# A change to a kernel

A Trainium2 kernel in Tile. Each change is traced through the code before it is run; then its result is given, and at the end why.

## The inputs

From the reference program:

~~~python
D_MODEL = 1024
BATCH = 1
SEQ = 512
DEPTH = 1
GRID_W = 64
CTX_LEN = 256
N_MOD = 6
EPS = 1e-6
NEG_INF = -1e30
D_MIX = D_MODEL
NA_HEAD_DIM = 64
D_NA = D_MIX // 2
NA_HEADS = D_NA // NA_HEAD_DIM
NA_WIN_H = 8
NA_WIN_W = 16
RPB_H = 2 * NA_WIN_H - 1
RPB_W = 2 * NA_WIN_W - 1
D_HY = D_MIX // 4
HY_ORDER = 2
HY_SHORT = 3
HY_EMB = 33
HY_FILT = 64
HY_FAST_DECAY = 0.3
HY_SLOW_DECAY = 1.5
HY_TARGET = 1e-2
D_CF = D_MIX - D_NA - D_HY
CF_KERNEL = 31
D_IN = 3 * D_NA + (HY_ORDER + 1) * D_HY + 2 * D_CF
N_EXPERTS = 16
EC_CAPACITY = 2
EXPERT_FF = 2 * D_MODEL
kernel_name = 'hybrid_na_hyena_conformer_ecmoe_dit'
~~~

The reference program's inputs, by name, type and shape:

~~~text
x: float32 [1, 512, 1024]
c: float32 [1, 1024]
ctx: float32 [1, 256, 1024]
c_ctx: float32 [1024]
w_mod: float32 [1, 1024, 6144]
b_mod: float32 [1, 6144]
norm1_g: float32 [1, 1024]
norm2_g: float32 [1, 1024]
w_in: float32 [1, 1024, 2816]
na_rpb: float32 [1, 8, 15, 31]
hy_short_w: float32 [1, 3, 768]
hy_short_b: float32 [1, 768]
hy_filt_w1: float32 [1, 33, 64]
hy_filt_b1: float32 [1, 64]
hy_filt_freq: float32 [1, 64]
hy_filt_w2: float32 [1, 64, 64]
hy_filt_b2: float32 [1, 64]
hy_filt_w3: float32 [1, 64, 1024]
hy_bias_d: float32 [1, 2, 256]
cf_dw_w: float32 [1, 31, 256]
cf_dw_b: float32 [1, 256]
cf_ln_g: float32 [1, 256]
cf_ln_b: float32 [1, 256]
w_out: float32 [1, 1024, 1024]
router_w: float32 [1, 1024, 16]
expert_w1: float32 [1, 16, 1024, 2048]
expert_w3: float32 [1, 16, 1024, 2048]
expert_w2: float32 [1, 16, 2048, 1024]
final_norm_g: float32 [1024]
~~~

## The kernel

This version passes the check below. Parts that the changes do not touch are left out, as marked.

~~~python
import math
from collections import deque
from contextlib import ExitStack
import concourse.bass as bass
import concourse.tile as tile
from concourse import mybir
from concourse._compat import with_exitstack
FT = mybir.dt.float32
FR = mybir.dt.float32r
I32 = mybir.dt.int32
U32 = mybir.dt.uint32
AF = mybir.ActivationFunctionType
OP = mybir.AluOpType
AX = mybir.AxisListType
PSUM = bass.MemoryType.PSUM
DRAM = bass.MemoryType.DRAM
D = 1024
S = 512
NCTX = 256
E = 16
CAP = 64
FF = 2048
EPS = 1e-6
NU = 21
RPBW = 63
P1 = {}
# ... lines 27 to 29 left out
    P1[_name] = slice(_n, _n + _w)
    _n += _w
P1N = _n
C1 = {}
_n = 0
for _name, _w in (("id", 128), ("e0", 128), ("e32", 128), ("e2", 128), ("sel", 384), ("mask", 96)):
    C1[_name] = slice(_n, _n + _w)
    _n += _w
C1N = _n
KB = [0, 8, 24, 32]
TYPE = [0, 1, 1, 2]
OFF = [15, 7, -1]
@with_exitstack
def hybrid_kernel(ctx: ExitStack, tc: tile.TileContext, a, out: bass.AP):
    nc = tc.nc
    ctx.enter_context(tc.manual_schedule())
    small = ctx.enter_context(tc.tile_pool(name="small", bufs=1))
    big = ctx.enter_context(tc.tile_pool(name="big", bufs=NU))
    work = ctx.enter_context(tc.tile_pool(name="work", bufs=6))
    psum = ctx.enter_context(tc.tile_pool(name="psum", bufs=2, space=PSUM))
    dram = ctx.enter_context(tc.tile_pool(name="dram", bufs=1, space=DRAM))
    used = [0]
    ready = {}
    limit = [6]
    trace = []
    def U(name, dt=FT):
        used[0] += 1
        trace.append((name, used[0], len(ready)))
        assert used[0] <= NU, (name, trace[-60:])
        return big.tile([128, 2048], dt, name=name, tag="U")
    loads = deque()
    def pump(keep=0):
        while loads and used[0] < NU - keep and len(ready) < limit[0]:
            loads.popleft()()
    def free(k=1, keep=0):
        used[0] -= k
        pump(keep)
    def free_only(k=1):
        used[0] -= k
    def psA(name="psA"):
        return psum.tile([128, 512], FT, name=name, tag="A", bufs=4)
    def psT(name="psT"):
        return psum.tile([128, 512], FT, name=name, tag="T", bufs=2)
    def psY(name="psY"):
        return psum.tile([128, 512], FT, name=name, tag="Y", bufs=2)
    def W(name="w", dt=FT):
        return work.tile([128, 514], dt, name=name, tag="w")[:, 0:512]
    mm = nc.tensor.matmul
    alt = [0]
    def copy(out_, in_):
        alt[0] ^= 1
        if alt[0]:
            nc.scalar.activation(out_, in_, AF.Copy)
        else:
            nc.vector.tensor_copy(out_, in_)
    p1 = small.tile([128, P1N], FT, name="p1")
    nc.scalar.dma_start(p1, a["p1"])
    c1 = small.tile([128, C1N], FT, name="c1")
    nc.scalar.dma_start(c1, a["c1"])
    ident = c1[:, C1["id"]]
    bmod = small.tile([32, 512], FT, name="bmod", tag="s2")
    nc.scalar.dma_start(bmod, a["bmod"])
    eps = small.tile([128, 1], FT, name="eps")
    nc.vector.memset(eps, EPS)
    ones = small.tile([128, 128], FT, name="ones")
    nc.vector.memset(ones, 1.0 / 256.0)
    iota = small.tile([128, 512], FT, name="iota")
    nc.gpsimd.iota(iota.rearrange("p (c r) -> p c r", r=8), pattern=[[1, 64], [64, 8]], base=0,
                   channel_multiplier=0, allow_small_or_imprecise_dtypes=True)
    g1bc = small.tile([128, D], FT, name="g1bc")
    g2h = small.tile([128, 512], FT, name="g2h")
    A1 = small.tile([128, 2, 8], FT, name="A1")
    B1 = small.tile([128, 2, 8], FT, name="B1")
    A2 = small.tile([128, 8], FT, name="A2")
    B2 = small.tile([128, 8], FT, name="B2")
    def small_t(name, n, dt=FT, bufs=4):
        return work.tile([128, n], dt, name=name, tag=name, bufs=bufs)
    def rsqrt_mean(dst, ss, n):
        v = small_t("rv", n)
        t = small_t("rt", n)
        y = small_t("ry", n, I32)
        nc.vector.tensor_scalar(v, ss, 1.0 / D, EPS, op0=OP.mult, op1=OP.add)
        nc.vector.tensor_scalar(y, v.bitcast(I32), -0.5, 1597463007.0, op0=OP.mult, op1=OP.add)
        yf = y.bitcast(FT)
        for i in range(3):
            nc.vector.tensor_mul(t, yf, yf)
            nc.vector.tensor_mul(t, t, v)
            nc.vector.tensor_scalar(t, t, -0.5, 1.5, op0=OP.mult, op1=OP.add)
            nc.vector.tensor_mul(dst if i == 2 else yf, yf, t)
    x = a["x"].rearrange("(r c) d -> c r d", r=8)
    o_rows = out.rearrange("(r c) d -> c r d", r=8)
    def load(key, src, view=lambda t: t):
        def go():
            t = U("ld")
            nc.sync.dma_start(view(t), src)
            ready[key] = t
        loads.append(go)
    def take(key):
        while key not in ready:
            assert loads and used[0] < NU, key
            loads.popleft()()
        return ready.pop(key)
    def load_x(tag, i):
        def go():
            t = U("ld")
            for h in range(2):
                b = 2 * i + h
                nc.sync.dma_start(t[:, h * D:(h + 1) * D], x[16 * b:16 * b + 16])
            ready[tag, i] = t
        loads.append(go)
    v512 = lambda t: t.rearrange("p (k n) -> p k n", n=512)
    load_x("x", 0)
    load_x("x", 1)
    def load_dz():
        t = U("ld")
        nc.sync.dma_start(t[:, :1024].rearrange("p (j n) -> p j n", n=256),
                          a["decay"].rearrange("(j p) n -> p j n", p=128))
        nc.sync.dma_start(t[0:33, 1024:1536], a["zt"])
        nc.sync.dma_start(t[0:1, 1536:2048], a["drow"])
        ready["dz"] = t
    loads.append(load_dz)
    def load_w3():
        t = U("ld")
        nc.sync.dma_start(t[0:64, :1024], a["fw3"])
        ready["fw3"] = t
    loads.append(load_w3)
    load("dc", a["dftc"].rearrange("(j p) f -> p j f", p=128), v512)
    load("ds", a["dfts"].rearrange("(j p) f -> p j f", p=128), v512)
    def load_wm(g, k):
        load(("wm", g, k), a["w_mod"][k * 128:(k + 1) * 128, g * 2048:(g + 1) * 2048])
    def load_win(c, u):
        n, c0 = CH[c]
        w_in = a["w_in"][:, c0:c0 + n]
        kk = 2048 // n
        load(("win", c, u), w_in[u * kk * 128:(u + 1) * kk * 128].rearrange("(k p) n -> p k n", p=128),
             lambda t: t.rearrange("p (k n) -> p k n", n=n))
    CH = {"cf": (512, 2304), "hy0": (512, 1536), "hy1": (256, 2048), "q": (512, 0), "k": (512, 512), "v": (512, 1024)}
# ... lines 167 to 170 left out
    for k in range(8):
        load_wm(1, k)
        if k == 5:
            load_win("hy0", 0)
    for k in range(8):
        load_wm(2, k)
        if k == 2:
            load_win("hy0", 1)
        if k == 6:
            load_win("hy1", 0)
    load("wf", a["wf"].rearrange("(j p) m f -> p j (m f)", p=128), lambda t: t.rearrange("p (j n) -> p j n", n=1024))
    load("wi", a["wi"].rearrange("(j p) m t -> p j (m t)", p=128), v512)
    load_win("q", 0)
    load_win("q", 1)
# ... lines 185 to 190 left out
    def load_g(i):
        def go():
            t = U("ld")
            for h in range(4):
                src = bass.AP(tensor=rp.tensor, offset=rp.offset + (4 * i + h) * 15 * RPBW,
                              ap=[[1, 16], [RPBW, 8], [1, 7 * RPBW + 48]])
                nc.gpsimd.dma_start(t[:, h * 512:h * 512 + 7 * RPBW + 48], src)
            ready["g", i] = t
        loads.append(go)
# ... lines 200 to 206 left out
    for e in range(E):
        for k in range(8):
            load(("w1", e, k), a["w1"][e, k * 128:(k + 1) * 128, :])
            load(("w3", e, k), a["w3"][e, k * 128:(k + 1) * 128, :])
        for j in range(8):
            load(("w2", e, j), a["w2"][e, j * 256:(j + 1) * 256].rearrange("(k p) n -> p k n", p=128),
                 lambda t: t.rearrange("p (k n) -> p k n", n=1024))
    def norm_rows(src, n, dst, ss, name):
        for i in range(n):
            nc.scalar.activation(dst[i], src[i], AF.Square, accum_out=ss[:, i:i + 1])
        rs = small.tile([128, n], FT, name=name)
        rsqrt_mean(rs, ss[:, :n], n)
        for i in range(n):
            nc.vector.tensor_scalar(dst[i], src[i], rs[:, i:i + 1], None, op0=OP.mult)
    xa = [take(("x", 0)), take(("x", 1))]
    ss = small.tile([128, 4], FT, name="ssx")
    xn = [U("xn0"), U("xn1")]
    pump(8)
    half = lambda t, i: t[:, i * D:(i + 1) * D]
    norm_rows([half(xa[b // 2], b % 2) for b in range(4)], 4, [half(xn[b // 2], b % 2) for b in range(4)], ss, "rsx")
    free_only(2)
    hr = [U("hr0"), U("hr1")]
    def transpose_rows(src, n, dst, ncol):
        for i in range(n):
            for k4 in range(2):
                p = psT("pT")
                for k in range(4):
                    nc.tensor.transpose(p[:, k * 128:(k + 1) * 128],
                                        src[i][:, (4 * k4 + k) * 128:(4 * k4 + k + 1) * 128], ident)
                copy(dst(k4)[:, :, i * 128:(i + 1) * 128], p.rearrange("p (k n) -> p k n", n=128))
    transpose_rows([half(xn[b // 2], b % 2) for b in range(4)], 4, lambda k4: v512(hr[k4]), 512)
    free_only(2)
    sc2 = small.tile([128, 2, 8], FT, name="sc2")
    nc.scalar.activation(sc2.rearrange("p v k -> p (v k)"), p1[:, 0:16], AF.Silu)
    SC = small.tile([128, 8, 32], FT, name="SC")
    nc.vector.tensor_copy(SC.rearrange("p k (v n) -> p v k n", v=2),
# ... lines 243 to 247 left out
    TWO_PI = 2 * math.pi
    C_HI = 6.28125
    C_MID = float(int((TWO_PI - C_HI) * 2 ** 21)) / 2 ** 21
    C_LO = TWO_PI - C_HI - C_MID
    MAGIC = 12582912.0
    def filt_layer(dst, w, rhs, b):
        ps = psA("pF")
        mm(ps[0:64], w, rhs, start=True, stop=True)
        arg = W("arg")
        n = W("nper")
        nc.vector.tensor_scalar(arg[0:64], ps[0:64], b, ffr, op0=OP.add, op1=OP.mult)
        nc.vector.tensor_scalar(n[0:64], arg[0:64], 1.0 / TWO_PI, MAGIC, op0=OP.mult, op1=OP.add)
        nc.vector.tensor_scalar(n[0:64], n[0:64], MAGIC, None, op0=OP.subtract)
        for cst in (C_HI, C_MID, C_LO):
            nc.vector.scalar_tensor_tensor(arg[0:64], n[0:64], -cst, arg[0:64], op0=OP.mult, op1=OP.add)
        nc.vector.tensor_scalar(arg[0:64], arg[0:64], 3.1415925, -3.1415925, op0=OP.min, op1=OP.max)
        nc.scalar.activation(dst, arg[0:64], AF.Sin)
# ... lines 265 to 287 left out
    K = [U("K0"), U("K1")]
    for f in range(4):
        for ri, (mat, rhs) in enumerate(((dc, sm), (ds, df))):
# ... lines 291 to 293 left out
            for o in range(2):
                copy(K[o][:, (2 * f + ri) * 256:(2 * f + ri + 1) * 256], ps[:, o * 256:(o + 1) * 256])
    free_only(4)
    pump(8)
    def adaln(g):
        ps = psY("pM")
        for k in range(8):
            w = take(("wm", g, k))
            for j in range(4):
                mm(ps[32 * j:32 * j + 32], SC[:, k, :], w[:, j * 512:(j + 1) * 512], start=(k == 0), stop=False)
            free_only(1)
            pump(ADA_KEEP[g])
            yield
        sel = c1[0:32, C1["sel"]].rearrange("p (j m) -> p j m", m=32)
        for j in range(4):
            mm(ps[32 * j:32 * j + 32], sel[:, 4 * g + j, :], bmod, start=False, stop=True)
        row = W("mrow")
        nc.scalar.activation(row, ps, AF.Copy)
        yield
        p = psT("pT")
        for blk in range(4):
            nc.tensor.transpose(p[:, blk * 128:(blk + 1) * 128], row[:, blk * 128:(blk + 1) * 128], ident)
        mT = work.tile([128, 4, 8], FT, name="mT", tag="mT", bufs=2)
        nc.vector.tensor_copy(mT, p.rearrange("p (b c n) -> p b c n", b=4, n=16)[:, :, :, 0])
        m4 = mT.rearrange("p b (j v) -> p j v b", v=2)
        def ab(dst, j, v, gain):
            d = dst.rearrange("p (j b) -> p j b", j=2)
            if gain is None:
                nc.vector.tensor_copy(d, m4[:, j:j + 2, v])
            else:
                nc.vector.scalar_tensor_tensor(d, m4[:, j:j + 2, v], 1.0, gain.rearrange("p (j b) -> p j b", j=2),
                                               op0=OP.add, op1=OP.mult)
        def bcast(dst, m):
            q = psY("pB")
            mm(q, m, row, start=True, stop=True)
            copy(dst, q)
        if g == 0:
            for v in range(2):
                ab(B1[:, v], 0, v, None)
                ab(A1[:, v], 2, v, p1[:, P1["n1"]])
        elif g == 1:
            bcast(g1bc[:, 0:512], c1[:, C1["e0"]])
            bcast(g1bc[:, 512:1024], c1[:, C1["e32"]])
            ab(B2, 2, 0, None)
        else:
            ab(A2, 0, 0, p1[:, P1["n2"]])
            bcast(g2h, c1[:, C1["e2"]])
        yield
    ADA_KEEP = [8, 9, 6]
    for _ in adaln(0):
        pass
    def modulate_split(src, n, v, name):
        nu = (8 * n) // 2048
        hi = [U(name + "h", FR) for _ in range(nu)]
        lo = [U(name + "l", FR) for _ in range(nu)]
        per = 2048 // n
        at = lambda t, k: t[k // per].rearrange("p (k n) -> p k n", n=n)[:, k % per]
        for k in range(8):
            nc.vector.tensor_scalar(src(k), src(k), A1[:, v, k:k + 1], B1[:, v, k:k + 1], op0=OP.mult, op1=OP.add)
            nc.scalar.activation(at(hi, k), src(k), AF.Copy)
            nc.vector.tensor_sub(at(lo, k), src(k), at(hi, k).bitcast(FT))
        return (lambda k: at(hi, k)), (lambda k: at(lo, k))
    hh, hl = modulate_split(lambda k: v512(hr[k // 4])[:, k % 4], 512, 0, "h")
    free_only(2)
    pump(6)
    def split(raw, keep):
        hi = U("wh", FR)
        lo = U("wl", FR)
        for i in range(4):
            s = slice(i * 512, (i + 1) * 512)
            nc.scalar.activation(hi[:, s], raw[:, s], AF.Copy)
            nc.gpsimd.tensor_sub(lo[:, s], raw[:, s], hi[:, s].bitcast(FT))
        free(1, keep)
        return hi, lo
    def mm3(ps, l, r, start, stop):
        mm(ps, l[0], r[0], start=start, stop=False)
        mm(ps, l[0], r[1], start=False, stop=False)
        mm(ps, l[1], r[0], start=False, stop=stop)
    mixT = {}
# ... lines 373 to 375 left out
    yc = [v512(ycv)[:, i] for i in range(2)]
    tr = lambda t: t.rearrange("p (r c) -> p c r", r=8)
    cr = lambda t: t.rearrange("p (c r) -> p c r", r=8)
# ... lines 379 to 383 left out
    def evac_cf(m, ps):
        if m >= 2:
            sig[m - 2] = W("sig")
            nc.scalar.activation(sig[m - 2], ps, AF.Sigmoid)
        else:
            nc.vector.tensor_mul(tr(glt[m][:, 15:527]), cr(ps), cr(sig[m]))
    def conv_cf():
        for i in range(2):
            nc.vector.tensor_scalar(yc[i], glt[i][:, 0:512], cw[:, i, 0:1],
                                    p1[:, P1["cb"].start + i:P1["cb"].start + i + 1], op0=OP.mult, op1=OP.add)
            for j in range(1, 31):
                nc.vector.scalar_tensor_tensor(yc[i], glt[i][:, j:j + 512], cw[:, i, j:j + 1], yc[i],
                                               op0=OP.mult, op1=OP.add)
                if j % 2 == 0:
                    yield
    def ln_cf():
        ps = psY("pL")
# ... lines 401 to 408 left out
        ps = psY("pL")
# ... lines 410 to 412 left out
        rs = W("rs")
        nc.scalar.activation(sd, ps, AF.Sqrt, bias=eps)
        nc.vector.reciprocal(rs, sd)
        mixT[1] = U("mixT1")
        for i in range(2):
            nc.vector.tensor_mul(yc[i], yc[i], rs)
            nc.scalar.activation(cr(v512(mixT[1])[:, 2 + i]), tr(yc[i]), AF.Silu,
                                 scale=p1[:, P1["lg"].start + i:P1["lg"].start + i + 1],
                                 bias=p1[:, P1["lb"].start + i:P1["lb"].start + i + 1])
        free_only(2)
        yield
    sw = p1[:, P1["sw"]].rearrange("p (i k) -> p i k", i=6)
    hx = [None, None, None]
    def evac_hy(i, ps):
# ... lines 427 to 430 left out
        u = work.tile([128, 514], FT, name="u", tag="w")
# ... lines 432 to 439 left out
    def hyena():
# ... lines 441 to 444 left out
        for o in range(2):
# ... lines 446 to 461 left out
            Y = U("Y")
# ... lines 463 to 477 left out
            for i in range(2):
# ... lines 479 to 488 left out
                if o == 0:
                    nc.vector.tensor_mul(hz[:, i], cv, gate)
                else:
                    nc.vector.tensor_mul(cr(v512(mixT[1])[:, i]), tr(cv), tr(gate))
                yield
            free_only(1)
        free_only(6)
        pump(PKEEP[0])
    qT = kT = None
    att = {}
    def evac_q(m, ps):
        if m == 0:
            att["q"] = U("qT")
        nc.scalar.activation(v512(att["q"])[:, m], ps, AF.Copy, scale=0.125)
    def evac_k(m, ps):
        if m == 0:
            att["k"] = U("kT")
        copy(v512(att["k"])[:, m], ps)
    def evac_v(b, ps):
        if b == 0:
            att["v"] = U("v")
        copy(v512(att["v"])[:, b], ps)
    PKEEP = [0]
    def project(c, ntile, evac, order=None, ctx_part=None, keep=0):
        n, _ = CH[c]
        pss = {}
        nu = 2 if n == 512 else 1
        kk = 8 // nu
        parts = []
        for u in range(nu):
            raw = take(("win", c, u))
            hi, lo = split(raw, keep)
            vw = lambda t: t.rearrange("p (k n) -> p k n", n=n)
            hi, lo = vw(hi), vw(lo)
            parts.append((hi, lo))
            for m in (order or range(ntile)):
                if u == 0:
                    pss[m] = psA("pP")
                for k in range(kk):
                    kg = u * kk + k
                    s = slice(m * 128, (m + 1) * 128)
                    st, sp = kg == 0, kg == 7
                    if c == "v":
                        mm3(pss[m], (hh(kg)[:, s], hl(kg)[:, s]), (hi[:, k], lo[:, k]), st, sp)
                    else:
                        mm3(pss[m], (hi[:, k, s], lo[:, k, s]), (hh(kg), hl(kg)), st, sp)
                if u == nu - 1:
                    evac(m, pss.pop(m))
                yield
            if ctx_part is None:
                free(2, keep)
        if ctx_part is not None:
            yield from ctx_part(parts)
            free(2 * nu, keep)
    def drive(main, *bg):
        bg = [b for b in bg if b is not None]
        for _ in main:
            for b in list(bg):
                if next(b, "end") == "end":
                    bg.remove(b)
        return bg
    def finish(*gens):
        for g in gens:
            for _ in g:
                pass
# ... lines 554 to 563 left out
    def ctx_prep():
# ... lines 565 to 567 left out
        cnr = [half(cn, i) for i in range(2)]
        ssc = small.tile([128, 2], FT, name="ssc")
        norm_rows(rows, 2, cnr, ssc, "rsc")
        free_only(1)
        yield
        hcr = U("hcr")
        v256 = hcr.rearrange("p (k n) -> p k n", n=256)
        transpose_rows(cnr, 2, lambda k4: v256[:, 4 * k4:4 * k4 + 4], 256)
        free_only(1)
        yield
        att["hc"] = modulate_split(lambda k: v256[:, k], 256, 1, "hc")
        free_only(1)
        yield
# ... lines 581 to 584 left out
    kv = {}
    def ctx_k(parts):
        ch, cl = att["hc"]
        kv["c"] = U("kcvc")
        kc = kv["c"][:, 0:1024].rearrange("p (m n) -> p m n", n=256)
        for m2 in range(2):
# ... lines 591 to 597 left out
            copy(kc[:, 2 * m2:2 * m2 + 2], ps)
    def ctx_v(parts):
        ch, cl = att["hc"]
        vc = kv["c"][:, 1024:2048].rearrange("p (m n) -> p m n", n=512)
        for j in range(2):
            ps = psA("pC")
            s = slice(j * 128, (j + 1) * 128)
            for kg in range(8):
                hi, lo = parts[kg // 4]
                mm3(ps, (ch(kg)[:, s], cl(kg)[:, s]), (hi[:, kg % 4], lo[:, kg % 4]), kg == 0, kg == 7)
                if kg == 3:
                    yield
            copy(vc[:, j], ps)
            yield
    finish(project("k", 4, evac_k, ctx_part=ctx_k, keep=6))
    finish(project("v", 4, evac_v, ctx_part=ctx_v, keep=4))
    free_only(6)
    vodd = U("vodd")
    vv = v512(att["v"])
    vo = v512(vodd)
    for i in range(3):
# ... lines 619 to 624 left out
    TM = [U(f"tm{i}") for i in range(3)]
# ... lines 626 to 636 left out
    mixT[0] = U("mixT0")
# ... lines 638 to 640 left out
    wov = [w.rearrange("p (k n) -> p k n", n=1024) for w in wo]
    xblk = lambda b: xr[b // 2][:, (b % 2) * D:(b % 2 + 1) * D]
    scratch = dram.tile([S, D], FT, name="xn2")
    scr = scratch.rearrange("(r c) d -> c r d", r=8)
    affT = small.tile([16, 512], FT, name="affT", tag="s2")
    def scores(b, h):
        hp, pr = h // 2, slice(64 * (h % 2), 64 * (h % 2) + 64)
        ps = psA("pS")
        mm(ps[:, 0:256], qT[pr, hp, 128 * b:128 * b + 128], kT[pr, hp, 8 * KB[b]:8 * KB[b] + 256], start=True, stop=True)
        mm(ps[:, 256:512], qT[pr, hp, 128 * b:128 * b + 128], kc[pr, hp], start=True, stop=True)
        p = W("P")
        m2 = small_t("m2", 4, bufs=6)
        nc.vector.tensor_tensor_reduce(out=p[:, 0:256], in0=ps[:, 0:256], in1=tmv(TYPE[b], h), scale=1.0, scalar=-3e38,
                                       op0=OP.add, op1=OP.max, accum_out=m2[:, 0:1])
        nc.vector.reduce_max(m2[:, 1:2], ps[:, 256:512], axis=AX.X)
        nc.vector.tensor_scalar(m2[:, 2:3], m2[:, 0:1], m2[:, 1:2], -1.0, op0=OP.max, op1=OP.mult)
        s2 = small_t("s2", 4, bufs=6)
        nc.scalar.activation(p[:, 0:256], p[:, 0:256], AF.Exp, bias=m2[:, 2:3], accum_out=s2[:, 0:1])
        nc.scalar.activation(p[:, 256:512], ps[:, 256:512], AF.Exp, bias=m2[:, 2:3], accum_out=s2[:, 1:2])
        nc.vector.tensor_add(s2[:, 2:3], s2[:, 0:1], s2[:, 1:2])
        nc.vector.reciprocal(s2[:, 3:4], s2[:, 2:3])
        nc.vector.tensor_scalar(p, p, s2[:, 3:4], None, op0=OP.mult)
        return p
    def ptrans(p):
        t = psT("pT")
        for i in range(4):
            nc.tensor.transpose(t[:, i * 128:(i + 1) * 128], p[:, i * 128:(i + 1) * 128], ident)
        pt = W("PT")
        copy(pt, t)
        return pt
    def av(b, hp, pts):
        ps = psY("pO")
        for i in range(4):
            for s in range(2):
                h = 2 * hp + s
                v = vblk(KB[b] + 16 * i) if i < 2 else vc[:, i - 2]
                mm(ps[64 * s:64 * s + 64, 0:128], v[:, 64 * h:64 * h + 64], pts[s][:, i * 128:(i + 1) * 128],
                   start=(i == 0), stop=(i == 3))
        copy(v512(mixT[0])[:, hp, 128 * b:128 * b + 128], ps[:, 0:128])
    def attention(b):
        ps = deque()
        pend = deque()
        for h in range(10):
            if h < 8:
                ps.append(scores(b, h))
            if h >= 2:
                pend.append(ptrans(ps.popleft()))
                if len(pend) == 2:
                    av(b, (h - 2) // 2, [pend.popleft(), pend.popleft()])
    def out_proj(b):
        for n in range(2):
            ps = psA("pX")
            ks = [4, 5, 6, 7, 0, 1, 2, 3]
            for i, k in enumerate(ks):
                mm(ps, v512(mixT[k // 4])[:, k % 4, 128 * b:128 * b + 128], wov[k // 2][:, k % 2, n * 512:(n + 1) * 512],
                   start=(i == 0), stop=(i == 7))
            s = slice(n * 512, (n + 1) * 512)
            t = W("t")
            nc.vector.tensor_mul(t, ps, g1bc[:, s])
            nc.vector.tensor_add(xblk(b)[:, s], xblk(b)[:, s], t)
    def route(b):
        rt = U("route")
        xn2 = rt[:, 0:D]
        s1 = small_t("s1", 1)
        nc.scalar.activation(xn2, xblk(b), AF.Square, accum_out=s1)
        rs = small_t("r1", 1)
        rsqrt_mean(rs, s1, 1)
        nc.vector.tensor_scalar(xn2, xblk(b), rs, None, op0=OP.mult)
        nc.gpsimd.dma_start(scr[16 * b:16 * b + 16], xn2)
        h2 = rt[:, D:2 * D].rearrange("p (k n) -> p k n", k=8)
        for k4 in range(2):
            p = psT("pT")
            for k in range(4):
                nc.tensor.transpose(p[:, k * 128:(k + 1) * 128], xn2[:, (4 * k4 + k) * 128:(4 * k4 + k + 1) * 128], ident)
            for k in range(4):
                modulate2(h2[:, 4 * k4 + k], p[:, k * 128:(k + 1) * 128], 4 * k4 + k)
        free_only(1)
        pl = psY("pR")
        rw = p1[:, P1["rw"]].rearrange("p (k e) -> p k e", e=16)
        for k in range(8):
            mm(pl[0:16, 0:128], rw[:, k], h2[:, k], start=(k == 0), stop=(k == 7))
        lt = small_t("lt", 128, bufs=2)
        nc.scalar.activation(lt[0:16], pl[0:16, 0:128], AF.Copy)
        p2 = psY("pR")
        nc.tensor.transpose(p2[:, 0:16], lt[0:16, :], ident[0:16, 0:16])
        mx = small_t("mx", 2)
        nc.vector.reduce_max(mx[:, 0:1], p2[:, 0:16], axis=AX.X)
        nc.vector.tensor_scalar(mx[:, 1:2], mx[:, 0:1], -1.0, None, op0=OP.mult)
        ex = small_t("ex", 16)
        sm_ = small_t("sme", 2)
        nc.scalar.activation(ex, p2[:, 0:16], AF.Exp, bias=mx[:, 1:2], accum_out=sm_[:, 0:1])
        nc.vector.reciprocal(sm_[:, 1:2], sm_[:, 0:1])
        nc.vector.tensor_scalar(ex, ex, sm_[:, 1:2], None, op0=OP.mult)
        p3 = psY("pR")
        nc.tensor.transpose(p3[0:16, 0:128], ex, ident)
        nc.vector.tensor_copy(affT.rearrange("e (r c) -> e c r", r=8)[:, 16 * b:16 * b + 16],
                              p3[0:16, 0:128].rearrange("e (c r) -> e c r", r=8))
    def modulate2(dst, src, k):
        alt[0] ^= 1
        if alt[0]:
            nc.scalar.activation(dst, src, AF.Identity, scale=A2[:, k:k + 1], bias=B2[:, k:k + 1])
        else:
            nc.vector.tensor_scalar(dst, src, A2[:, k:k + 1], B2[:, k:k + 1], op0=OP.mult, op1=OP.add)
    for b in range(4):
        attention(b)
        if b:
            out_proj(b - 1)
            route(b - 1)
    free_only(8)
    out_proj(3)
    free_only(6)
    pump(5)
    route(3)
    vals = small.tile([16, 2, CAP], FT, name="vals")
    idx = small.tile([16, CAP], U32, name="idx")
    for r in range(CAP // 8):
        s = slice(8 * r, 8 * r + 8)
        nc.vector.max(vals[:, 0, s], affT)
        nc.vector.max_index(idx[:, s], vals[:, 0, s], affT)
        if r < CAP // 8 - 1:
            nc.vector.match_replace(out=affT, in_to_replace=vals[:, 0, s], in_values=affT, imm_value=-1.0)
    idxf = small.tile([16, 2, CAP], FT, name="idxf")
    for i in range(2):
        nc.vector.tensor_copy(idxf[:, i], idx)
    nc.vector.tensor_copy(vals[:, 1], vals[:, 0])
    pi = psY("pI")
    nc.tensor.transpose(pi[:, 0:16], idxf.rearrange("e a b -> e (a b)"), ident[0:16, 0:16])
    nc.tensor.transpose(pi[:, 16:32], vals.rearrange("e a b -> e (a b)"), ident[0:16, 0:16])
    ig = small.tile([128, 32], FT, name="ig")
    nc.vector.tensor_copy(ig, pi[:, 0:32])
    idxp = small.tile([128, 8], I32, name="idxp")
# ... lines 772 to 774 left out
    def gather(i):
        xgs[i] = U("xg")
        nc.gpsimd.indirect_dma_start(out=xgs[i][:, 0:D], out_offset=None, in_=scratch[:, :],
                                     in_offset=bass.IndirectOffsetOnAxis(ap=idxp[:, i:i + 1], axis=0))
    def pair_T(i):
        xg = xgs.pop(i)
        xT = xg[:, D:2 * D].rearrange("p (k n) -> p k n", k=8)
        for k4 in range(2):
            p = psT("pT")
            for k in range(4):
                nc.tensor.transpose(p[:, k * 128:(k + 1) * 128], xg[:, (4 * k4 + k) * 128:(4 * k4 + k + 1) * 128], ident)
            for k in range(4):
                modulate2(xT[:, 4 * k4 + k], p[:, k * 128:(k + 1) * 128], 4 * k4 + k)
        xTs[i] = xT
    def scatter(e, yg, oh):
        for c in range(4):
            for h in range(2):
                pr = slice(64 * h, 64 * h + 64)
                ps = psT("pZ")
                mm(ps, oh[pr, 128 * c:128 * c + 128], yg[pr], start=True, stop=True)
                dst = xblk(c)[:, 512 * h:512 * h + 512]
                nc.vector.tensor_add(dst, dst, ps)
# ... lines 797 to 801 left out
    for e in range(E):
        xT = xTs[e // 2]
# ... lines 804 to 826 left out
        for f in range(4):
# ... lines 828 to 831 left out
            sl = work.tile([128, 4, 64], FT, name="sl", tag="sl", bufs=2)
# ... lines 833 to 835 left out
        py = psY("py")
        for j in range(8):
            w2 = take(("w2", e, j))
            for i in range(2):
                f = 2 * j + i
                for h in range(2):
                    mm(py[64 * h:64 * h + 64], hT[:, f], w2[:, i * 1024 + 512 * h:i * 1024 + 512 * h + 512],
                       start=(f == 0), stop=(f == 15))
            free(1, 2)
        yg = W("yg")
        nc.vector.scalar_tensor_tensor(yg, py, ig[:, 16 + e:17 + e], g2h, op0=OP.mult, op1=OP.mult)
        prev = (e, yg, oh)
    fg = U("fg")
    nc.scalar.dma_start(fg[:, :D], bass.AP(tensor=a["fng"].tensor, offset=a["fng"].offset, ap=[[0, 128], [1, D]]))
    scatter(*prev)
    for b in range(4):
        o = half(U("o"), 0)
        s1 = small_t("s1", 1)
        nc.scalar.activation(o, xblk(b), AF.Square, accum_out=s1)
        rs = small_t("r1", 1)
        rsqrt_mean(rs, s1, 1)
        nc.vector.scalar_tensor_tensor(o, xblk(b), rs, fg[:, :D], op0=OP.mult, op1=OP.mult)
        nc.sync.dma_start(o_rows[16 * b:16 * b + 16], o)
def _constants():
    import numpy as np
    f32 = np.float32
    f = np.arange(512)
    th = lambda t2: np.pi * (((2 * f[:, None] + 1) * t2[None, :]) % 4096) / 2048.0
    sg = np.where(f % 2 == 0, 1.0, -1.0)[:, None]
    j2 = 2 * np.arange(512)
    dftc = np.cos(th(j2)).T
    dfts = (sg * np.sin(th(j2))).T
    h2 = 2 * np.arange(256) + 1
    wp = np.cos(th(h2)) + sg * np.sin(th(h2))
    wm = np.cos(th(h2)) - sg * np.sin(th(h2))
    wf = np.stack([wp.T, wm.T], axis=1)
    wi = np.stack([wp, wm], axis=1) / 1024.0
    pos = np.arange(512, dtype=f32)[:, None]
    t = pos / f32(511)
    fb = np.linspace(1e-4, 15, 16, dtype=f32)[None, :]
    ang = (fb * f32(2.0 * math.pi) * pos / f32(512)).astype(f32)
    z = np.concatenate([t, np.cos(ang), -np.sin(ang)], axis=-1).astype(f32)
    rate = np.abs(np.linspace(math.log(1e-2) / 1.5, math.log(1e-2) / 0.3, 256, dtype=f32))
    decay = np.exp((-t * rate).astype(f32))
    c1 = np.zeros((128, C1N), f32)
    c1[:, C1["id"]] = np.eye(128)
    c1[0, C1["e0"]] = 1
    c1[32, C1["e32"]] = 1
    e2 = np.zeros((128, 128))
    e2[64, :64] = 1
    e2[96, 64:] = 1
    c1[:, C1["e2"]] = e2
    sel = np.zeros((128, 12, 32))
    for j in range(12):
        sel[j, j] = 1
    c1[:, C1["sel"]] = sel.reshape(128, -1)
    mask = np.zeros((128, 3, 32))
    for ty, b in enumerate((0, 1, 3)):
        for p in range(128):
            col = 16 * b + p // 8
            lo = min(max(col - 8, 0), 48)
            key = KB[b] + np.arange(32)
            mask[p, ty] = np.where((key >= lo) & (key < lo + 16), 0.0, -1e30)
    c1[:, C1["mask"]] = mask.reshape(128, -1)
    return {k: np.ascontiguousarray(v.astype(f32)) for k, v in
            dict(dftc=dftc, dfts=dfts, wf=wf, wi=wi, zt=z.T, decay=decay, c1=c1).items()}
# ... lines 902 to 904 left out
    p1 = np.zeros((128, P1N), f32)
# ... lines 906 to 920 left out
    bmod = np.zeros((32, 512), f32)
# ... lines 922 to 928 left out
_OUTS = [((512, 1024), 'float32')]
def kernel(**inputs):
# ... lines 931 to 939 left out
    for name, v in host.items():
        v = _np.ascontiguousarray(v)
        arrays[f"in_{name}_dram"] = v
        args[name] = nc.dram_tensor(f"in_{name}_dram", v.shape, _mybir.dt.from_np(v.dtype), kind="ExternalInput").ap()
    shape, dtype = _OUTS[0]
    o = nc.dram_tensor("out_0_dram", shape, _mybir.dt.from_np(_np.dtype(dtype)), kind="ExternalOutput").ap()
# ... lines 946 to 950 left out
~~~

## The check

Each version is built for the chip and then run in the instruction-level simulator with its race detector on. The run must end, and the outputs must be finite and agree with the reference within bounds. A version can fail by a data race, a semaphore race, a deadlock, NaN or inf, wrong values, a read of memory that it has not written, or a refusal by the build. The simulator fills memory that was never written with NaN and refuses most reads of bytes that still belong to an earlier tile. Tile gives a tile its slot at its first write; tiles of one tag take their slots in the order in which the code first writes them, while other ready work may be reordered; a deadlock over slots is found when the kernel is built. The race detector takes semaphore waits and drains, with what follows from them, as order. Queue order serves between TensorE's matmuls and transposes, except in the row-tile case below; on another engine it does not order a compute instruction's write after an earlier compute instruction's read, whatever the distance. It also counts as data races, when nothing orders them, two engines on one PSUM bank and 32-partition quadrant, reads included; two matmuls from different row tiles of one tiling mode into one bank and quadrant; and two Pool instructions in which different Q7 cores both read or both write the same 16 partitions, the cores being counted from each operand's start partition. A wait on an engine's compute instruction covers its earlier compute instructions. Most reads of SBUF or PSUM bytes last written under another tensor's name are refused, padding included.

## Change 1, to the kernel above

~~~diff
--- before.py
+++ after.py
@@ -42,7 +42,6 @@
 @with_exitstack
 def hybrid_kernel(ctx: ExitStack, tc: tile.TileContext, a, out: bass.AP):
     nc = tc.nc
-    ctx.enter_context(tc.manual_schedule())
     small = ctx.enter_context(tc.tile_pool(name="small", bufs=1))
     big = ctx.enter_context(tc.tile_pool(name="big", bufs=NU))
     work = ctx.enter_context(tc.tile_pool(name="work", bufs=6))
@@ -50,7 +49,7 @@
     dram = ctx.enter_context(tc.tile_pool(name="dram", bufs=1, space=DRAM))
     used = [0]
     ready = {}
-    limit = [6]
+    limit = [12]
     trace = []
     def U(name, dt=FT):
         used[0] += 1
@@ -94,14 +93,15 @@
     ones = small.tile([128, 128], FT, name="ones")
     nc.vector.memset(ones, 1.0 / 256.0)
     iota = small.tile([128, 512], FT, name="iota")
-    nc.gpsimd.iota(iota.rearrange("p (c r) -> p c r", r=8), pattern=[[1, 64], [64, 8]], base=0,
-                   channel_multiplier=0, allow_small_or_imprecise_dtypes=True)
+    nc.gpsimd.iota(iota, pattern=[[1, 512]], base=0, channel_multiplier=0, allow_small_or_imprecise_dtypes=True)
     g1bc = small.tile([128, D], FT, name="g1bc")
     g2h = small.tile([128, 512], FT, name="g2h")
     A1 = small.tile([128, 2, 8], FT, name="A1")
     B1 = small.tile([128, 2, 8], FT, name="B1")
     A2 = small.tile([128, 8], FT, name="A2")
     B2 = small.tile([128, 8], FT, name="B2")
+    rwA = small.tile([128, 8, 16], FT, name="rwA")
+    rwB = small.tile([128, 16], FT, name="rwB")
     def small_t(name, n, dt=FT, bufs=4):
         return work.tile([128, n], dt, name=name, tag=name, bufs=bufs)
     def rsqrt_mean(dst, ss, n):
@@ -116,8 +116,7 @@
             nc.vector.tensor_mul(t, t, v)
             nc.vector.tensor_scalar(t, t, -0.5, 1.5, op0=OP.mult, op1=OP.add)
             nc.vector.tensor_mul(dst if i == 2 else yf, yf, t)
-    x = a["x"].rearrange("(r c) d -> c r d", r=8)
-    o_rows = out.rearrange("(r c) d -> c r d", r=8)
+    x = a["x"].rearrange("(b p) d -> p b d", p=128)
     def load(key, src, view=lambda t: t):
         def go():
             t = U("ld")
@@ -132,31 +131,35 @@
     def load_x(tag, i):
         def go():
             t = U("ld")
-            for h in range(2):
-                b = 2 * i + h
-                nc.sync.dma_start(t[:, h * D:(h + 1) * D], x[16 * b:16 * b + 16])
+            nc.sync.dma_start(t.rearrange("p (b d) -> p b d", b=2), x[:, 2 * i:2 * i + 2])
             ready[tag, i] = t
         loads.append(go)
     v512 = lambda t: t.rearrange("p (k n) -> p k n", n=512)
-    load_x("x", 0)
-    load_x("x", 1)
     def load_dz():
         t = U("ld")
+        nc.sync.dma_start(t[0:33, 1024:1536], a["zt"])
+        nc.sync.dma_start(t[0:1, 1536:2048], a["drow"])
         nc.sync.dma_start(t[:, :1024].rearrange("p (j n) -> p j n", n=256),
                           a["decay"].rearrange("(j p) n -> p j n", p=128))
-        nc.sync.dma_start(t[0:33, 1024:1536], a["zt"])
-        nc.sync.dma_start(t[0:1, 1536:2048], a["drow"])
         ready["dz"] = t
     loads.append(load_dz)
+    load_x("x", 0)
     def load_w3():
         t = U("ld")
         nc.sync.dma_start(t[0:64, :1024], a["fw3"])
         ready["fw3"] = t
     loads.append(load_w3)
+    load_x("x", 1)
     load("dc", a["dftc"].rearrange("(j p) f -> p j f", p=128), v512)
     load("ds", a["dfts"].rearrange("(j p) f -> p j f", p=128), v512)
     def load_wm(g, k):
-        load(("wm", g, k), a["w_mod"][k * 128:(k + 1) * 128, g * 2048:(g + 1) * 2048])
+        c0 = 512 * ADA_C0[g]
+        if g < 2:
+            load(("wm", g, k), a["w_mod"][k * 128:(k + 1) * 128, c0:c0 + 2048])
+        else:
+            load(("wm", g, k), a["w_mod"][k * 256:(k + 1) * 256, c0:c0 + 1024].rearrange("(k p) n -> p k n", p=128),
+                 lambda t: t.rearrange("p (k n) -> p k n", n=1024))
+    ADA_C0 = [0, 4, 8, 10]
     def load_win(c, u):
         n, c0 = CH[c]
         w_in = a["w_in"][:, c0:c0 + n]
@@ -172,11 +175,10 @@
         load_wm(1, k)
         if k == 5:
             load_win("hy0", 0)
-    for k in range(8):
+    load_win("hy0", 1)
+    for k in range(4):
         load_wm(2, k)
-        if k == 2:
-            load_win("hy0", 1)
-        if k == 6:
+        if k == 1:
             load_win("hy1", 0)
     load("wf", a["wf"].rearrange("(j p) m f -> p j (m f)", p=128), lambda t: t.rearrange("p (j n) -> p j n", n=1024))
     load("wi", a["wi"].rearrange("(j p) m t -> p j (m t)", p=128), v512)
@@ -208,6 +210,9 @@
         for k in range(8):
             load(("w1", e, k), a["w1"][e, k * 128:(k + 1) * 128, :])
             load(("w3", e, k), a["w3"][e, k * 128:(k + 1) * 128, :])
+        if e == 0:
+            for k in range(4):
+                load_wm(3, k)
         for j in range(8):
             load(("w2", e, j), a["w2"][e, j * 256:(j + 1) * 256].rearrange("(k p) n -> p k n", p=128),
                  lambda t: t.rearrange("p (k n) -> p k n", n=1024))
@@ -233,8 +238,10 @@
                 for k in range(4):
                     nc.tensor.transpose(p[:, k * 128:(k + 1) * 128],
                                         src[i][:, (4 * k4 + k) * 128:(4 * k4 + k + 1) * 128], ident)
-                copy(dst(k4)[:, :, i * 128:(i + 1) * 128], p.rearrange("p (k n) -> p k n", n=128))
-    transpose_rows([half(xn[b // 2], b % 2) for b in range(4)], 4, lambda k4: v512(hr[k4]), 512)
+                copy(dst(k4, i), p.rearrange("p (k n) -> p k n", n=128) if n == 2 else
+                     p.rearrange("p (k r c) -> p k r c", r=2, c=64))
+    transpose_rows([half(xn[b // 2], b % 2) for b in range(4)], 4,
+                   lambda k4, b: v512(hr[k4]).rearrange("p k (c r) -> p k r c", r=8)[:, :, 2 * b:2 * b + 2], 512)
     free_only(2)
     sc2 = small.tile([128, 2, 8], FT, name="sc2")
     nc.scalar.activation(sc2.rearrange("p v k -> p (v k)"), p1[:, 0:16], AF.Silu)
@@ -296,25 +303,42 @@
     free_only(4)
     pump(8)
     def adaln(g):
+        ncol, c0 = ADA[g]
         ps = psY("pM")
+        j0 = 2 if g == 3 else 0
+        per = 2048 // (512 * ncol)
         for k in range(8):
-            w = take(("wm", g, k))
-            for j in range(4):
-                mm(ps[32 * j:32 * j + 32], SC[:, k, :], w[:, j * 512:(j + 1) * 512], start=(k == 0), stop=False)
-            free_only(1)
-            pump(ADA_KEEP[g])
-            yield
+            if k % per == 0:
+                w = take(("wm", g, k // per)).rearrange("p (k j n) -> p k j n", k=per, n=512)
+            for j in range(ncol):
+                q = 32 * (j0 + j)
+                mm(ps[q:q + 32], SC[:, k, :], w[:, k % per, j], start=(k == 0), stop=False)
+            if k % per == per - 1:
+                free_only(1)
+                pump(ADA_KEEP[g])
+                yield
         sel = c1[0:32, C1["sel"]].rearrange("p (j m) -> p j m", m=32)
-        for j in range(4):
-            mm(ps[32 * j:32 * j + 32], sel[:, 4 * g + j, :], bmod, start=False, stop=True)
+        for j in range(ncol):
+            q = 32 * (j0 + j)
+            mm(ps[q:q + 32], sel[:, c0 + j, :], bmod, start=False, stop=True)
         row = W("mrow")
-        nc.scalar.activation(row, ps, AF.Copy)
+        pr = slice(32 * j0, 32 * (j0 + ncol))
+        nc.scalar.activation(row[pr], ps[pr], AF.Copy)
         yield
+        def bcast(dst, m):
+            q = psY("pB")
+            mm(q, m[pr], row[pr], start=True, stop=True)
+            copy(dst, q)
+        if g == 3:
+            bcast(g2h, c1[:, C1["e2"]])
+            return
         p = psT("pT")
+        nr = 32 * ncol
         for blk in range(4):
-            nc.tensor.transpose(p[:, blk * 128:(blk + 1) * 128], row[:, blk * 128:(blk + 1) * 128], ident)
+            nc.tensor.transpose(p[:, blk * nr:(blk + 1) * nr], row[pr, blk * 128:(blk + 1) * 128], ident[pr, pr])
         mT = work.tile([128, 4, 8], FT, name="mT", tag="mT", bufs=2)
-        nc.vector.tensor_copy(mT, p.rearrange("p (b c n) -> p b c n", b=4, n=16)[:, :, :, 0])
+        nc.vector.tensor_copy(mT[:, :, 0:2 * ncol],
+                              p[:, 0:4 * nr].rearrange("p (b c n) -> p b c n", b=4, n=16)[:, :, :, 0])
         m4 = mT.rearrange("p b (j v) -> p j v b", v=2)
         def ab(dst, j, v, gain):
             d = dst.rearrange("p (j b) -> p j b", j=2)
@@ -323,10 +347,6 @@
             else:
                 nc.vector.scalar_tensor_tensor(d, m4[:, j:j + 2, v], 1.0, gain.rearrange("p (j b) -> p j b", j=2),
                                                op0=OP.add, op1=OP.mult)
-        def bcast(dst, m):
-            q = psY("pB")
-            mm(q, m, row, start=True, stop=True)
-            copy(dst, q)
         if g == 0:
             for v in range(2):
                 ab(B1[:, v], 0, v, None)
@@ -337,9 +357,15 @@
             ab(B2, 2, 0, None)
         else:
             ab(A2, 0, 0, p1[:, P1["n2"]])
-            bcast(g2h, c1[:, C1["e2"]])
+            rw = p1[:, P1["rw"]].rearrange("p (k e) -> p k e", e=16)
+            nc.vector.tensor_mul(rwA, rw, A2[:, :, None].to_broadcast([128, 8, 16]))
+            q = psY("pB")
+            for k in range(8):
+                mm(q[:, 0:16], B2[:, k:k + 1].to_broadcast([128, 128]), rw[:, k], start=(k == 0), stop=(k == 7))
+            nc.vector.tensor_copy(rwB, q[:, 0:16])
         yield
-    ADA_KEEP = [8, 9, 6]
+    ADA_KEEP = [6, 9, 9, 3]
+    ADA = [(4, 0), (4, 4), (2, 8), (2, 10)]
     for _ in adaln(0):
         pass
     def modulate_split(src, n, v, name):
@@ -416,7 +442,7 @@
         mixT[1] = U("mixT1")
         for i in range(2):
             nc.vector.tensor_mul(yc[i], yc[i], rs)
-            nc.scalar.activation(cr(v512(mixT[1])[:, 2 + i]), tr(yc[i]), AF.Silu,
+            nc.scalar.activation(v512(mixT[1])[:, 2 + i], yc[i], AF.Silu,
                                  scale=p1[:, P1["lg"].start + i:P1["lg"].start + i + 1],
                                  bias=p1[:, P1["lb"].start + i:P1["lb"].start + i + 1])
         free_only(2)
@@ -489,7 +515,7 @@
                 if o == 0:
                     nc.vector.tensor_mul(hz[:, i], cv, gate)
                 else:
-                    nc.vector.tensor_mul(cr(v512(mixT[1])[:, i]), tr(cv), tr(gate))
+                    nc.vector.tensor_mul(v512(mixT[1])[:, i], cv, gate)
                 yield
             free_only(1)
         free_only(6)
@@ -508,7 +534,7 @@
         if b == 0:
             att["v"] = U("v")
         copy(v512(att["v"])[:, b], ps)
-    PKEEP = [0]
+    PKEEP = [11]
     def project(c, ntile, evac, order=None, ctx_part=None, keep=0):
         n, _ = CH[c]
         pss = {}
@@ -572,7 +598,7 @@
         yield
         hcr = U("hcr")
         v256 = hcr.rearrange("p (k n) -> p k n", n=256)
-        transpose_rows(cnr, 2, lambda k4: v256[:, 4 * k4:4 * k4 + 4], 256)
+        transpose_rows(cnr, 2, lambda k4, i: v256[:, 4 * k4:4 * k4 + 4, 128 * i:128 * i + 128], 256)
         free_only(1)
         yield
         att["hc"] = modulate_split(lambda k: v256[:, k], 256, 1, "hc")
@@ -609,8 +635,8 @@
                     yield
             copy(vc[:, j], ps)
             yield
-    finish(project("k", 4, evac_k, ctx_part=ctx_k, keep=6))
-    finish(project("v", 4, evac_v, ctx_part=ctx_v, keep=4))
+    finish(project("k", 4, evac_k, ctx_part=ctx_k, keep=8))
+    finish(project("v", 4, evac_v, ctx_part=ctx_v, keep=6))
     free_only(6)
     vodd = U("vodd")
     vv = v512(att["v"])
@@ -641,8 +667,7 @@
     wov = [w.rearrange("p (k n) -> p k n", n=1024) for w in wo]
     xblk = lambda b: xr[b // 2][:, (b % 2) * D:(b % 2 + 1) * D]
     scratch = dram.tile([S, D], FT, name="xn2")
-    scr = scratch.rearrange("(r c) d -> c r d", r=8)
-    affT = small.tile([16, 512], FT, name="affT", tag="s2")
+    affT = small.tile([16, 512], FT, name="affT")
     def scores(b, h):
         hp, pr = h // 2, slice(64 * (h % 2), 64 * (h % 2) + 64)
         ps = psA("pS")
@@ -676,7 +701,7 @@
                 v = vblk(KB[b] + 16 * i) if i < 2 else vc[:, i - 2]
                 mm(ps[64 * s:64 * s + 64, 0:128], v[:, 64 * h:64 * h + 64], pts[s][:, i * 128:(i + 1) * 128],
                    start=(i == 0), stop=(i == 3))
-        copy(v512(mixT[0])[:, hp, 128 * b:128 * b + 128], ps[:, 0:128])
+        copy(tr(v512(mixT[0])[:, hp])[:, 16 * b:16 * b + 16], cr(ps[:, 0:128]))
     def attention(b):
         ps = deque()
         pend = deque()
@@ -705,64 +730,78 @@
         nc.scalar.activation(xn2, xblk(b), AF.Square, accum_out=s1)
         rs = small_t("r1", 1)
         rsqrt_mean(rs, s1, 1)
-        nc.vector.tensor_scalar(xn2, xblk(b), rs, None, op0=OP.mult)
-        nc.gpsimd.dma_start(scr[16 * b:16 * b + 16], xn2)
-        h2 = rt[:, D:2 * D].rearrange("p (k n) -> p k n", k=8)
+        xT = rt[:, D:2 * D].rearrange("p (k n) -> p k n", k=8)
         for k4 in range(2):
             p = psT("pT")
             for k in range(4):
-                nc.tensor.transpose(p[:, k * 128:(k + 1) * 128], xn2[:, (4 * k4 + k) * 128:(4 * k4 + k + 1) * 128], ident)
-            for k in range(4):
-                modulate2(h2[:, 4 * k4 + k], p[:, k * 128:(k + 1) * 128], 4 * k4 + k)
-        free_only(1)
+                nc.tensor.transpose(p[:, k * 128:(k + 1) * 128],
+                                    xblk(b)[:, (4 * k4 + k) * 128:(4 * k4 + k + 1) * 128], ident)
+            copy(xT[:, 4 * k4:4 * k4 + 4], p.rearrange("p (k n) -> p k n", n=128))
         pl = psY("pR")
-        rw = p1[:, P1["rw"]].rearrange("p (k e) -> p k e", e=16)
         for k in range(8):
-            mm(pl[0:16, 0:128], rw[:, k], h2[:, k], start=(k == 0), stop=(k == 7))
-        lt = small_t("lt", 128, bufs=2)
+            mm(pl[0:16, 0:128], rwA[:, k], xT[:, k], start=(k == 0), stop=(k == 7))
+        lt = W("lt")[:, 0:128]
         nc.scalar.activation(lt[0:16], pl[0:16, 0:128], AF.Copy)
         p2 = psY("pR")
         nc.tensor.transpose(p2[:, 0:16], lt[0:16, :], ident[0:16, 0:16])
+        lg = small_t("lg", 16)
+        nc.vector.scalar_tensor_tensor(lg, p2[:, 0:16], rs, rwB, op0=OP.mult, op1=OP.add)
         mx = small_t("mx", 2)
-        nc.vector.reduce_max(mx[:, 0:1], p2[:, 0:16], axis=AX.X)
+        nc.vector.reduce_max(mx[:, 0:1], lg, axis=AX.X)
         nc.vector.tensor_scalar(mx[:, 1:2], mx[:, 0:1], -1.0, None, op0=OP.mult)
         ex = small_t("ex", 16)
         sm_ = small_t("sme", 2)
-        nc.scalar.activation(ex, p2[:, 0:16], AF.Exp, bias=mx[:, 1:2], accum_out=sm_[:, 0:1])
+        nc.scalar.activation(ex, lg, AF.Exp, bias=mx[:, 1:2], accum_out=sm_[:, 0:1])
         nc.vector.reciprocal(sm_[:, 1:2], sm_[:, 0:1])
         nc.vector.tensor_scalar(ex, ex, sm_[:, 1:2], None, op0=OP.mult)
         p3 = psY("pR")
         nc.tensor.transpose(p3[0:16, 0:128], ex, ident)
-        nc.vector.tensor_copy(affT.rearrange("e (r c) -> e c r", r=8)[:, 16 * b:16 * b + 16],
-                              p3[0:16, 0:128].rearrange("e (c r) -> e c r", r=8))
+        nc.vector.tensor_copy(affT[:, 128 * b:128 * b + 128], p3[0:16, 0:128])
+        nc.vector.tensor_scalar(xn2, xblk(b), rs, None, op0=OP.mult)
+        nc.gpsimd.dma_start(scratch[128 * b:128 * b + 128], xn2)
+        free(1, KEEP_R[0])
     def modulate2(dst, src, k):
         alt[0] ^= 1
         if alt[0]:
             nc.scalar.activation(dst, src, AF.Identity, scale=A2[:, k:k + 1], bias=B2[:, k:k + 1])
         else:
             nc.vector.tensor_scalar(dst, src, A2[:, k:k + 1], B2[:, k:k + 1], op0=OP.mult, op1=OP.add)
+    vals = small.tile([16, 2, CAP], FT, name="vals")
+    idxf = small.tile([16, 2, CAP], FT, name="idxf")
+    lv = [small.tile([16, CAP], FT, name=f"lv{i}") for i in range(2)]
+    li = [small.tile([16, CAP], U32, name=f"li{i}") for i in range(2)]
+    lf = [small.tile([16, CAP], FT, name=f"lf{i}") for i in range(2)]
+    def best(i, t0, t1):
+        src = affT[:, t0:t1]
+        for r in range(CAP // 8):
+            s = slice(8 * r, 8 * r + 8)
+            nc.vector.max(lv[i][:, s], src)
+            nc.vector.max_index(li[i][:, s], lv[i][:, s], src)
+            if r < CAP // 8 - 1:
+                nc.vector.match_replace(out=src, in_to_replace=lv[i][:, s], in_values=src, imm_value=-1.0)
+        nc.vector.tensor_scalar(lf[i], li[i], float(t0), None, op0=OP.add)
+    KEEP_R = [4]
     for b in range(4):
         attention(b)
-        if b:
-            out_proj(b - 1)
-            route(b - 1)
-    free_only(8)
-    out_proj(3)
-    free_only(6)
-    pump(5)
-    route(3)
-    vals = small.tile([16, 2, CAP], FT, name="vals")
-    idx = small.tile([16, CAP], U32, name="idx")
-    for r in range(CAP // 8):
-        s = slice(8 * r, 8 * r + 8)
-        nc.vector.max(vals[:, 0, s], affT)
-        nc.vector.max_index(idx[:, s], vals[:, 0, s], affT)
-        if r < CAP // 8 - 1:
-            nc.vector.match_replace(out=affT, in_to_replace=vals[:, 0, s], in_values=affT, imm_value=-1.0)
-    idxf = small.tile([16, 2, CAP], FT, name="idxf")
-    for i in range(2):
-        nc.vector.tensor_copy(idxf[:, i], idx)
-    nc.vector.tensor_copy(vals[:, 1], vals[:, 0])
+    free(8, 10)
+    for b in range(4):
+        if b == 3:
+            KEEP_R[0] = 3
+        out_proj(b)
+        if b == 3:
+            free(6, 4)
+        route(b)
+        if b == 2:
+            best(0, 0, 384)
+    best(1, 384, 512)
+    sel = small.tile([16, CAP], FT, name="sel")
+    bc = lambda t: t[:, None, :].to_broadcast([16, 2, CAP])
+    rv = lambda t: t[:, ::-1]
+    nc.vector.tensor_tensor(sel, lv[0], rv(lv[1]), op=OP.is_ge)
+    nc.vector.tensor_sub(lf[0], lf[0], rv(lf[1]))
+    nc.vector.tensor_mul(sel, sel, lf[0])
+    nc.vector.tensor_tensor(idxf, bc(sel), rv(lf[1])[:, None, :].to_broadcast([16, 2, CAP]), op=OP.add)
+    nc.vector.tensor_tensor(vals, bc(lv[0]), rv(lv[1])[:, None, :].to_broadcast([16, 2, CAP]), op=OP.max)
     pi = psY("pI")
     nc.tensor.transpose(pi[:, 0:16], idxf.rearrange("e a b -> e (a b)"), ident[0:16, 0:16])
     nc.tensor.transpose(pi[:, 16:32], vals.rearrange("e a b -> e (a b)"), ident[0:16, 0:16])
@@ -842,6 +881,9 @@
                     mm(py[64 * h:64 * h + 64], hT[:, f], w2[:, i * 1024 + 512 * h:i * 1024 + 512 * h + 512],
                        start=(f == 0), stop=(f == 15))
             free(1, 2)
+        if e == 0:
+            for _ in adaln(3):
+                pass
         yg = W("yg")
         nc.vector.scalar_tensor_tensor(yg, py, ig[:, 16 + e:17 + e], g2h, op0=OP.mult, op1=OP.mult)
         prev = (e, yg, oh)
@@ -855,7 +897,7 @@
         rs = small_t("r1", 1)
         rsqrt_mean(rs, s1, 1)
         nc.vector.scalar_tensor_tensor(o, xblk(b), rs, fg[:, :D], op0=OP.mult, op1=OP.mult)
-        nc.sync.dma_start(o_rows[16 * b:16 * b + 16], o)
+        nc.sync.dma_start(out[128 * b:128 * b + 128], o)
 def _constants():
     import numpy as np
     f32 = np.float32
~~~

### Trace

1. Hunks in order.
 - `manual_schedule()` goes; `limit` becomes 12.
 - `iota` is plain 0..511; `rwA`, `rwB` are new.
 - `x` loads as `(b p) d -> p b d`; `dz`, `x`, `fw3` loads reorder.
 - `w_mod` groups become 4, 4, 2, 2 column chunks, with group 3 loaded inside expert 0.
 - `transpose_rows` permutes; `adaln` is generalised and builds `rwA`/`rwB`.
 - `mixT[1]` writes lose their permutation; `av` gains one.
 - Keeps change; `affT` leaves tag `s2`.
 - `out_proj` and `route` follow all attention; `route` uses raw rows.
 - Top-64 becomes two `best` lists and a merge.
 - `adaln(3)` runs after `py`; output rows are natural.

2. Token order into attention. Partition p of block b is token 128b+p, row 2b+p//64, column p%64. The copy writes `(c r) -> r c` sliced `2 * b:2 * b + 2`, shape [128,4,2,64], from `r=2, c=64`. For b=3, rows 6 and 7 are filled. All 512 columns of `hr` are written, column-major as before. The context call has n=2 and takes the other branch, four chunks of 128.

3. Order out of attention. `av` holds 16 columns by 8 rows. `cr(ps[:, 0:128])` is [128,16,8], and `tr(...)[:, 16 * b:16 * b + 16]` is [128,16,8] with steps 1 and 64. Each b fills only 16 columns of every row. Does `out_proj(0)` read unwritten tokens? It follows the whole attention loop, so all four blocks are written.

4. `mixT[1]`. `evac_cf` writes `tr(glt)` from `cr(ps)`, so `yc` is natural and the direct write is natural too. The old hyena line paired `cr(mixT)` with `tr(cv)`, `tr(gate)`; dropping all three leaves natural order. `xblk`, `scratch`, `affT`, `iota` and the output then agree: token t is row t everywhere.

5. `adaln` shapes. For g=0, `per`=1 and the view is [128,1,4,512]. For g=2, `per`=2: the load takes 256 rows by 1024 columns from 4096, and k=7 uses tile 3, part 1. For g=3 the columns start at 5120. `sel[:, c0 + j]` reaches 11, the last of 12. With g=2, `nr`=64: transposes fill `p[:, 0:256]`, c=4, and `mT[:, :, 0:4]` is written; `ab(A2,0,0)` reads entries 0 and 2. No unwritten entry is touched.

6. Group 3 partitions. q is 64 and 96, `row[64:128]` is written, and `m[pr]`, `row[pr]` both start at partition 64. `e2` has ones at 64 and 96, so `g2h` is the old layout. The K=64 matmul goes to its own tile `pB`. If that takes pM's bank, pM's activation stands between the writes from different row tiles, and that wait orders them.

7. Slots of tag Y in expert 0. Order is `py`, `pM`, `pB`, with two slots. Does `pB` wait for `py`, whose reader `yg` needs `g2h`? `pM` is dead after `nc.scalar.activation(row[pr], ps[pr]...)`, before `pB` is first written, and slots come from a free pool. At most two are live; no cycle.

8. Late operands. `bmod` must survive to expert 0. `affT` no longer uses tag `s2`, so the printed code does not overwrite it. `SC` and `c1` have their own tags. `g2h` is first read by `yg` at e=0, after `adaln(3)`.

9. Routing algebra. Old logits are sum(rw·(x·rs·A2+B2)). New: `rwA`=rw·A2, the matmul on raw x, then `lg`=p2·rs+rwB. `rwB` sums B2·rw with a broadcast stationary operand, giving the same value on all 128 partitions. One input of `lg` is in PSUM, `rwB` and `rs` are in SBUF: legal by the Trainium skill's PSUM page. `B2` comes from group 1, whose loads precede group 2's; their drive lines are left out.

10. Selection. `best(0, 0, 384)` runs after `route(2)`, with columns 0..383 written; `best(1, 384, 512)` after `route(3)`. List 0 is descending, and the reversed list 1 is ascending. Elementwise max of the two is exactly the top 64 of the union. The index is sel·(lf0−lf1r)+lf1r with the same selector, so value and index pair up; all 64 entries of each list are written. The `::-1` views have step −1 inside one partition. Whether the builder's slicing accepts that is not shown; the encoding has a signed step.

11. U counts. After `free(8, 10)` about 8 tiles remain (xr 2, mixT 2, wo 4), pumped to 11. `route(0)` makes 12, then `free(1, 4)` pumps to 17; `route(1)` peaks at 18. At b=3 `free(6,4)` leaves 11 and refills to at most 17. Gather and expert allocation lines are left out, so that sum is not completed. `free(1, 2)` caps pumping at 19.

12. Reordering without manual scheduling. First writes of a tag stay in code order, so the earliest unfinished instruction can always get its slot if code-order liveness fits. Dependencies, including `scratch` writes before gathers and in-place `match_replace`, are tracked by Tile.

13. Space. Growth: `affT` 2048, `rwA` 512, `rwB` 64, `lg` 256, six lists 1536, `sel` 256; removed: `idx` 256, `lt` 1024. Net is about 3.4 KB. `big` holds 172032 bytes and the visible rest brings the total fairly near the usable size, but `p1` and expert tiles are left out, so no total can be formed.

14. Forecast. No printed line yields a race, an unwritten read or a wrong value. Remaining risks are refusal by space, the U assertion, or the reversed slice. The riskiest access is `pB` taken while `py` is live; the release of `pM` after its activation closes it. A pass is expected.

Verdict before the run: it passes the check (chance of passing: 72 in 100).

### Result

The version passed the check.

## Why change 1 passed

A near version deadlocked:

~~~text
DeadlockException: Deadlock detected!
Tile affT_1837 (needed by I-2760, InstTensorCopy from kernel.py::759) is waiting for a slot of tag 's2' of pool 'small' (bufs=1); all of that tag's slots are held by bmod_73.
Tile pR_2917 (needed by I-2918, InstMatmult from kernel.py::742) is waiting for a slot of tag 'Y' of pool 'psum' (bufs=2); all of that tag's slots are held by pR_2758, pR_2855.
If the tiles on a line above must be live at the same time, raise bufs= for their tag or give some of them another tag.
  line 988, in kernel: with _tile.TileContext(nc) as tc:
~~~

From that version to this one:

~~~diff
--- before.py
+++ after.py
@@ -668,5 +668,5 @@
     xblk = lambda b: xr[b // 2][:, (b % 2) * D:(b % 2 + 1) * D]
     scratch = dram.tile([S, D], FT, name="xn2")
-    affT = small.tile([16, 512], FT, name="affT", tag="s2")
+    affT = small.tile([16, 512], FT, name="affT")
     def scores(b, h):
         hp, pr = h // 2, slice(64 * (h % 2), 64 * (h % 2) + 64)
@@ -741,5 +741,5 @@
         for k in range(8):
             mm(pl[0:16, 0:128], rwA[:, k], xT[:, k], start=(k == 0), stop=(k == 7))
-        lt = small_t("lt", 128, bufs=2)
+        lt = W("lt")[:, 0:128]
         nc.scalar.activation(lt[0:16], pl[0:16, 0:128], AF.Copy)
         p2 = psY("pR")
~~~

The place most likely to break is the lifetime of `bmod`. It holds tag `s2` in pool `small`, which has `bufs=1`. The change moves its last read, `mm(ps[q:q + 32], sel[:, c0 + j, :], bmod, ...)`, into `adaln(3)` inside expert 0, after routing has written `affT`. The line that keeps this right is `affT = small.tile([16, 512], FT, name="affT")`, without `tag="s2"`.

The near version still had the tag, and its message says `affT_1837` waits for the slot that `bmod_73` holds. The waiting I-2760 is an InstTensorCopy, likely the copy from `p3` into `affT`. Because it cannot run, its `pR` tile stays held. `pR_2917` then finds both Y slots taken by `pR_2758` and `pR_2855`. The `pM` tile of `adaln(3)` is first written after these in tag Y, so the read that would free `bmod` is never reached.

The deciding rule comes from the check's text and the message: a tag's slot passes on only after release, and tiles of one tag are first written in code order. Before this change, `adaln(2)` made the last read of `bmod`, and routing, which needs the `A2` it builds, first wrote `affT` only later, so sharing the tag was safe. The `lt` hunk is likely only a saving of space.

On a chip. No chip run of this version is shown, and a pass in the simulator leaves that open.

The trace in hindsight. Step 8 decided it: `bmod` "must survive to expert 0" and `affT` has left `s2`. It spoke of overwriting, though, while the near run shows that sharing gives a slot wait and a deadlock at build. Step 14 ranked `pB` as riskiest and passed over this pair. Step 7 holds: `py` keeps one Y slot, while `pM` and `pB` use the other in turn. Step 13 recounts to 4672 − 1280 = 3392 bytes. Steps 9, 11 and 13 rested partly on left-out lines, and the "about 8 tiles" of step 11 was a guess. The pass settles the reversed slice, the space and the U assertion for the builder. The trace did not examine `lt` in tag `w`; the run accepted it.

To carry over. When a change moves the last read of a tile in a `bufs=1` tag to a later phase, list every other tile of that tag and check that none is first written before the moved read, especially if its writer also holds a PSUM slot.
